# A change to a kernel

A Trainium2 kernel in raw Bass. Each change is traced through the code before it is run; then its result is given, and at the end why.

## The inputs

From the reference program:

~~~python
D_MODEL = 1024
BATCH = 1
SEQ = 512
DEPTH = 1
MIX_WIDTH = D_MODEL
MOBA_WIDTH = MIX_WIDTH // 2
MOBA_HEAD_DIM = 64
MOBA_HEADS = MOBA_WIDTH // MOBA_HEAD_DIM
MOBA_BLOCK = 256
MOBA_TOPK = 3
QUERY_CHUNK = 128
GDN_WIDTH = MIX_WIDTH - MOBA_WIDTH
GDN_HEAD_DIM = 128
GDN_HEADS = GDN_WIDTH // GDN_HEAD_DIM
GDN_CONV = 4
GDN_CHUNK = 64
IN_SPLITS = (MOBA_WIDTH,) * 4 + (GDN_WIDTH,) * 4 + (GDN_HEADS, GDN_HEADS)
IN_WIDTH = sum(IN_SPLITS)
RMS_EPS = 1e-6
NEG_INF = -1e30
A_HEADS = 4
A_DK = 128
A_DV = 128
A_CHUNK = 64
A_QK_W = A_HEADS * A_DK
A_V_W = A_HEADS * A_DV
B_HEADS = 8
B_KV_GROUPS = 2
B_HPG = B_HEADS // B_KV_GROUPS
B_HEAD_DIM = 64
B_Q_W = B_HEADS * B_HEAD_DIM
B_KV_W = B_KV_GROUPS * B_HEAD_DIM
CMP_LEN = 32
CMP_STRIDE = 16
CMP_HIDDEN = 256
SEL_LEN = 64
SEL_TOPK = 16
WINDOW = 512
Q_BLOCK = 128
FORCE_SCORE = 1e4
NEG = -1e30
ROPE_THETA = 500000.0
ROT_DIM = B_HEAD_DIM // 4
D_FF = 4 * D_MODEL
EPS = 1e-6
N_IN = int(sum(IN_SIZES))
def setup_inputs(seed=0):
    out = dict(first_inputs(seed))
    for name, value in second_inputs(seed + 1).items():
        if name != "x":
            out[name + "_2"] = value
    return out
def setup_inputs(seed=0):
    import zlib
    import numpy as np
    out = dict(_drawn_inputs(seed))
    spreads = {}
    factors = {'norm1_g_2': 5.4,
     'lb_param_2': 2.814,
     'hgrn_norm_g_2': 8.0,
     'cmp_pe_k_2': 8.0,
     'cmp_pe_v_2': 38.128,
     'cmp_w1_k_2': 2.87,
     'cmp_w2_k_2': 2.875,
     'norm2_g_2': 14.184,
     'final_g_2': 7.791}
    for name, (base, spread) in spreads.items():
        noise = np.random.default_rng([zlib.crc32(name.encode()), seed]).standard_normal(out[name].shape)
        drawn = base * np.exp(spread * noise) if base else spread * noise
        out[name] = __import__('jax').numpy.asarray(drawn.astype(out[name].dtype))
    for name, factor in factors.items():
        out[name] = (out[name] * factor).astype(out[name].dtype)
    return out
~~~

## The kernel

This version passes the check below. Parts that the changes do not touch are left out, as marked.

~~~python
from contextlib import ExitStack
import numpy as np
import concourse.bass as bass
from concourse import mybir
F32 = mybir.dt.float32
F32R = mybir.dt.float32r
I32 = mybir.dt.int32
ALU = mybir.AluOpType
ACT = mybir.ActivationFunctionType
AX = mybir.AxisListType.X
P = 128
T = 512
NT = T // P
D = 1024
KD = D // P
# ... lines 16 to 18 left out
H1, DH = 8, 64
HG, DG = 4, 128
N_CMP, CMP_C = 31, 32
# ... lines 22 to 68 left out
CONST_COLS, N_CONST = _columns(
    [("ident", P), ("tri", P), ("ones", P), ("future", P), ("rope_swap", P)]
    + [(f"level{s}", P) for s in LEVELS]
    + [("alibi", T), ("causal", T), ("cmp_hide", NT * CMP_C), ("cmp_keep", NT * CMP_C),
# ... lines 73 to 76 left out
def constant_table():
# ... lines 78 to 87 left out
    for g in (0, DH):
# ... lines 89 to 95 left out
    put("alibi", np.where(dist >= 0, 0.5 * dist, BIG))
# ... lines 97 to 103 left out
    d = np.arange(P) % DH
# ... lines 105 to 112 left out
def two_blocks(nc, units, consts, params, x, w_ba, norm_post, final_g, positions, pe_kv, w1_kv, w2_kv, out):
# ... lines 114 to 116 left out
    def sb(name, shape, dtype, at):
        return nc.alloc_sbuf_tensor_at(name, shape, dtype, offset=base + int(at * KB))
    with ctx:
# ... lines 120 to 122 left out
        R = sb("rstd_row", [P, T], F32, 11.5)
# ... lines 124 to 130 left out
        ht_lo = sb("ht_lo", [P, KD, T], F32R, 80)
        def const(name):
            a, b = CONST_COLS[name]
            return C[:, a:b]
        def param(name, k=0, n=1):
            a = PARAM_COLS[name][0] + k
            return PAR[:, a:a + n]
        ident = const("ident")
        PB = sb("feature_major", [P, 20, T], F32, 96)
        PA = sb("token_major", [P, 3, NT, NC], F32, 136)
        V1, Z1, DZ = PA[:, 0], PA[:, 1], PA[:, 2]
        xn = sb("normalized", [P, NT, D], F32, 160)
        wba = sb("w_ba_sb", [P, KD, 8], F32, 176)
        wba_hi = sb("w_ba_hi", [P, KD, P], F32R, 177)
        wba_lo = sb("w_ba_lo", [P, KD, P], F32R, 181)
        ba_row = sb("ba_row", [P, T], F32, 185)
        conv4 = sb("conv_sum", [P, 4, T], F32, 188)
        diag = sb("rstd_diagonal", [P, T], F32, 204)
        KM = sb("gdn_k_tok", [P, HG, NT, DG], F32, 160)
        VM = sb("gdn_v_tok", [P, HG, NT, DG], F32, 168)
        GO = sb("gdn_out", [P, NT, HG, DG], F32, 112)
        g_names = ("KT", "TG", "IB", "EG", "DEC", "AT", "INT", "QD", "KBG", "KDEC", "VB", "U", "TI", "S")
        G = {n: sb(f"gdn_{n}", [P, HG, DG], F32, 176 + 2 * i) for i, n in enumerate(g_names)}
# ... lines 154 to 160 stand in the diff
        alibi = [sb("alibi_even", [P, T], F32, 176), sb("alibi_odd", [P, T], F32, 200)]
        mixed = sb("mixed", [P, NT, D], F32, 96)
        post_w = sb("norm_post_sb", [P, D], F32, 196)
        acc = [nc.alloc_psum_tensor(f"acc{b}", [P, NC], F32) for b in range(4)]
        aux = [nc.alloc_psum_tensor(f"aux{b}", [P, NC], F32) for b in range(4)]
        consts_in, ident_in, params_in = sem("consts_in"), sem("ident_in"), sem("params_in")
        diag_ready, row_summed, row_ready = sem("diag_ready"), sem("row_summed"), sem("row_ready")
        x_in = [sem(f"x_in{q}") for q in range(4)]
        wait_passed = sem("wait_passed")
        small_in = sem("small_in")
        raw_in = [sem(f"raw_in{j}") for j in range(RING)]
        hi_split = sem("hi_split")
        w_split = sem("w_split")
        unit_used = sem("unit_used")
        acc_ready = [sem(f"acc_ready{b}") for b in range(3)]
        acc_out = [sem(f"acc_out{b}") for b in range(4)]
        dve = sem("dve_step")
        flipped = sem("flipped")
        flip_hi = sem("flip_hi")
        flip_lo = sem("flip_lo")
        stored = sem("stored")
        class Steps:
            def __init__(self, eng, semaphore):
# ... lines 184 to 204 left out
        def weight_piece(pe, unit, j, b, k0, hi, lo, slab, first, last, tokens_out):
# ... lines 206 to 210 left out
            for kk in range(2):
                k = k0 + kk
                cols = slice(b * P, (b + 1) * P)
# ... lines 214 to 260 left out
        def opening_slab(pe, unit, slab, tokens_out, count, chunk_ready, rows):
# ... lines 262 to 271 left out
            pe.wait_ge(diag_ready, rows + 1)
            nc.tensor.matmul(aux[0][:], const("ones"), diag[:], start=True, stop=True).then_inc(row_summed, 1)
# ... lines 274 to 299 left out
        def rstd_row(eng, step, rows):
# ... lines 301 to 305 left out
            eng.wait_ge(row_summed, rows + 1)
            nc.vector.tensor_copy(R[:], aux[0][:]).then_inc(row_ready, 1)
            eng.wait_ge(row_ready, rows + 1)
# ... lines 309 to 317 left out
        nmin, psum_, rs8 = small(0, 16), small(48, 16), small(80, 16)
        q_staged = sem("q_staged")
        scored = sem("scored")
        biased = sem("biased")
        probs = sem("probs_ready")
        probs_flipped = sem("probs_flipped")
        probs_out = sem("probs_out")
        weighed = sem("weighed")
        values_used = sem("values_used")
        STEPS = H1 * NT
        MOBA, SELECTED, WINDOW = 0, STEPS, 2 * STEPS
        class Banks:
            def __init__(self, scores, flips, values, q_st, pr, pt):
                self.scores, self.flips, self.values = scores, flips, values
                self.q_st, self.pr, self.pt, self.ring = q_st, pr, pt, len(scores)
                self.lag = max(1, self.ring - 2)
        def attention_on_tensor(pe, first, steps, B, keys, values, fill):
            def scores(n):
                if n >= steps:
                    return
                t = n % NT
                if n % 8 == 0:
                    pe.wait_ge(q_staged, first // 8 + n // 8 + 1)
# ... lines 341 to 348 stand in the diff
                    pe.wait_ge(probs_out, first + n - len(B.flips) + 1)
                for j in range(n % NT + 1):
                    done = nc.tensor.transpose(B.flips[n % len(B.flips)][:, j * P:(j + 1) * P],
                                               B.pr[:, n % B.ring, j * P:(j + 1) * P], ident)
                done.then_inc(probs_flipped, 1)
            def weigh(n):
                t = n % NT
                pe.wait_ge(probs_out, first + n + 1)
                back = min(n, len(B.values) - 1)
                pe.wait_ge(values_used, first + n - back + 1)
                for j in range(t + 1):
                    done = nc.tensor.matmul(B.values[n % len(B.values)][:, :DH],
                                            B.pt[:, n % 2, j * P:(j + 1) * P],
                                            values(n, j), start=j == 0, stop=j == t)
                done.then_inc(weighed, 1)
            for n in range(B.ring - 1):
                scores(n)
            for n in range(steps):
                scores(n + B.ring - 1)
                fill(n)
                flip(n)
                if n:
                    weigh(n - 1)
            weigh(steps - 1)
        def attention_on_scalar(act, first, steps, B, beside):
            def move(n):
                w = (n % NT + 1) * P
                act.wait_ge(probs_flipped, first + n + 1)
                nc.scalar.activation(B.pt[:, n % 2, :w], B.flips[n % len(B.flips)][:, :w],
                                     ACT.Copy).then_inc(probs_out, 1)
            for n in range(steps + B.lag):
                if n < steps:
# ... lines 381 to 384 left out
                    nc.scalar.activation(B.pr[:, n % B.ring, :w], B.pr[:, n % B.ring, :w], ACT.Exp,
                                         scale=-1.0, bias=nmin[:, m:m + 1],
                                         accum_out=psum_[:, m:m + 1]).then_inc(probs, 1)
                if n >= B.lag:
                    move(n - B.lag)
                beside(n)
        def attention_on_vector(eng, first, steps, B, step, stage, bias, gate, result, beside):
            def staged(pair):
                stage(pair, B.q_st[:, pair % 2]).then_inc(q_staged, 1)
            def negate(n):
                w, m = (n % NT + 1) * P, n % 16
                eng.wait_ge(scored, first + n + 2)
                if n >= B.ring:
                    eng.wait_ge(probs_flipped, first + n - B.ring + 1)
                alone(eng)
                nc.vector.tensor_tensor_reduce(
                    out=B.pr[:, n % B.ring, :w], in0=B.scores[n % B.ring][:, :w], in1=bias(n)[:, T - w:],
                    scale=1.0, scalar=3.0e38, op0=ALU.add, op1=ALU.min,
                    accum_out=nmin[:, m:m + 1]).then_inc(biased, 1)
            def finish(n):
                m = n % 16
                eng.wait_ge(probs, first + n + 1)
                step(nc.vector.reciprocal(rs8[:, m:m + 1], psum_[:, m:m + 1]))
                op = ALU.mult
                if gate is not None:
                    op = ALU.add
                    step(nc.vector.tensor_scalar(rs8[:, m:m + 1], rs8[:, m:m + 1], gate(n), None, ALU.mult))
                eng.wait_ge(weighed, first + n + 1)
                nc.vector.scalar_tensor_tensor(out=result(n), in0=B.values[n % len(B.values)][:, :DH],
                                               scalar=rs8[:, m:m + 1], in1=result(n),
                                               op0=ALU.mult, op1=op).then_inc(values_used, 1)
            staged(0)
            staged(1)
            for n in range(steps + B.ring):
                if n < steps:
                    negate(n)
                    if n % 8 == 2 and 8 < n < steps - 8:
                        staged(n // 8 + 1)
                if n >= B.ring:
                    finish(n - B.ring)
# ... lines 425 to 431 stand in the diff
        on = {n: sem(n) for n in names}
        def as_heads(bank):
            return bank[:].rearrange("p (h t) -> p h t", h=HG)
        def tile_of(buf, first, n):
            return buf[:, first:first + HG, bass.ts(n, P)]
        def heads(column):
            return column.rearrange("p (t h) -> p t h", h=HG)
        def spread(column, n):
            return column.unsqueeze(2).to_broadcast([P, HG, n])
        def each_head(table):
            return table.unsqueeze(1).to_broadcast([P, HG, table.shape[1]])
        moba_banks = Banks([aux[0], aux[1], acc[0], acc[1]], [aux[2], acc[2]], [aux[3], acc[3]], q_st1, pr1, pt1)
        PB2 = sb("feature_major_2", [P, 16, T], F32, 96)
        PA2 = sb("token_major_2", [P, 3, NT, NC], F32, 128)
        VH, AG, VSW = PA2[:, 0], PA2[:, 1], PA2[:, 2]
        YB = sb("y_b", [P, NT, NC], F32, 152)
        OA = sb("hgrn_out", [P, NT, HG, DG], F32, 152)
        hn = ("B", "E", "KD0", "KD1", "KT0", "KT1", "QL0", "QL1", "KL0", "KL1", "KTM", "AM", "SS", "SQ")
        HB = {n: sb(f"hgrn_{n}", [P, T], F32, 160 + 2 * i) for i, n in enumerate(hn)}
        LF = sb("hgrn_log_f", [P, HG, T], F32, 144)
        restart = sb("hgrn_restart", [P, T], F32, 188)
# ... lines 453 to 459 stand in the diff
        w2 = sb("cmp_w2", [P, 2, 2, P], F32, 128)
        hid4 = sb("cmp_hidden_4", [P, 2, 2, 4, CMP_C], F32, 130)
        hid = sb("cmp_hidden", [P, 2, 2, 2, CMP_C], F32, 132)
        pe = sb("cmp_positions", [P, 2, 16], F32, 133)
        kcz = sb("cmp_keys", [P, 2, CMP_C], F32, 133.25)
        sg = sb("branch_gates", [P, NT, N_GATE], F32, 133.5)
        vcz = sb("cmp_values", [P, 2, 4, DH], F32, 134)
        lc = sb("cmp_logits", [P, NT, 8, CMP_C], F32, 184)
        pc = sb("cmp_probs", [P, NT, 8, CMP_C], F32, 188)
        pct = sb("cmp_probs_t", [P, NT, 2, P], F32, 192)
        q_st2 = sb("q_staged_2", [P, 2, T], F32, 168)
        pr2 = sb("probs_2", [P, 2, T], F32, 172)
        pt2 = sb("probs_t_2", [P, 2, T], F32, 176)
        branch_banks = Banks([aux[0], aux[1]], [aux[2]], [aux[3]], q_st2, pr2, pt2)
        gate_a = sb("gate_tanh_a", [P, 8, T], F32, 96)
        gate_b = sb("gate_tanh_b", [P, 8, T], F32, 180)
        ya_hi, ya_lo = sb("ya_hi", [P, 4, T], F32R, 120), sb("ya_lo", [P, 4, T], F32R, 196)
        yb_hi, yb_lo = sb("yb_hi", [P, 4, T], F32R, 112), sb("yb_lo", [P, 4, T], F32R, 160)
        mt_hi, mt_lo = sb("mt_hi", [P, KD, T], F32R, 128), sb("mt_lo", [P, KD, T], F32R, 144)
        TM = sb("merged_b", [P, 2, T], F32, 168)
        ff_hi, ff_lo = sb("ff_hi", [P, 16, T], F32R, 96), sb("ff_lo", [P, 16, T], F32R, 128)
        ff_r, ff_s = sb("ff_relu", [P, 4, T], F32, 176), sb("ff_square", [P, 4, T], F32, 184)
        fin_w = sb("final_sb", [P, D], F32, 192)
        c1, c2, h_ss, h_rs = small(16, 4), small(20, 4), small(32, 16), small(48, 16)
        neg_c1, decs = small(28, 4), (small(24, 4), small(12, 4))
        mn16, sm16 = small(64, 16), small(80, 16)
        names2 = ("x2_squares normalized2 lb_in lb_tanh lb_done h_am gate_th h_th h_f h_lf h_b h_exps h_tail h_et "
                 "h_kl h_ktflip h_ktm h_attn h_kv h_states h_o h_oa h_summed rot_ready rot_used roped "
                 "cmp_moved cmp_blocks hid_out hid4_ready cmp_kv cmp_z c_scores c_shift c_exp c_probs "
                 "c_flip c_flip_out c_values c_out sine m_merged mt_hi_s mt_lo_s x3_squares "
                 "normalized3 square_s ffhi_s fflo_s x4_squares final_s trig_in gate_tanh v_scaled g_silu ya_ready hid_zero ").split()
        for n in names2:
            on[n] = sem(n)
        pos_in, fin_in, pe_in, w2_in = sem("pos_in"), sem("fin_in"), sem("pe_in"), sem("w2_in")
        w1_in = [sem(f"w1_in{j}") for j in range(2)]
        w1_used = sem("w1_used")
        CHUNKS = HG_CHUNK
        def chunked(buf):
            return buf[:].rearrange("p (t c s) -> p t c s", c=2, s=CHUNKS)
        ROPED = (12, 13, 14, 8, 9, 10, 11)
        N_ROPED = len(ROPED)
        def rotate(pe, bank, ch):
            nc.tensor.matmul(bank[:], const("rope_swap"), PB2[:, ch], start=True, stop=True)\
                .then_inc(on["rot_ready"], 1)
        def hgrn_head_on_tensor(pe, h, fill):
            KD, KT, QL, KL = (HB[f"{n}{h % 2}"] for n in ("KD", "KT", "QL", "KL"))
# ... lines 506 to 516 left out
            for t in range(NT):
                a, m, z = t * P, t * P + CHUNKS, (t + 1) * P
                qd = PB2[:, h]
# ... lines 520 to 547 left out
        def pe_second(pe):
# ... lines 549 to 589 left out
            for g in range(2):
                for hh in range(2):
                    done = nc.tensor.matmul(aux[3][:, g * DH:(g + 1) * DH], hid4[:, hh, g], w2[:, 1, hh, 0:DH],
# ... lines 593 to 595 left out
            for t in range(NT):
                for c in range(4):
                    o = aux[t // 2][:].rearrange("p (t g c k) -> p t c g k", t=2, g=2, c=4)[:, t % 2, c]
                    done = nc.tensor.matmul(o, PB2[:, 8 + c, t * P:(t + 1) * P], kcz[:], start=True, stop=True)
# ... lines 600 to 603 left out
                pe.wait_ge(on["c_probs"], a + 1)
                for t in range(2):
                    for g in range(2):
                        done = nc.tensor.transpose(aux[2 + a][:, (2 * t + g) * P:(2 * t + g + 1) * P],
                                                   pc[:, 2 * a + t, 4 * g:4 * g + 4], ident)
                done.then_inc(on["c_flip"], 1)
            for t in range(NT):
                pe.wait_ge(on["c_flip_out"], t // 2 + 1)
                if t >= 2:
                    pe.wait_ge(on["c_out"], t - 1)
                for g in range(2):
                    done = nc.tensor.matmul(aux[t % 2][:, g * 256:(g + 1) * 256], pct[:, t, g], vcz[:, g],
                                            start=True, stop=True)
                done.then_inc(on["c_values"], 1)
            pe.wait_ge(on["c_out"], NT)
            gates = [slab_in_pieces(pe, U_GATE + UPS * n, ht_hi, ht_lo, SLAB_GATE + n, False)
                     for n in range(1, GATE_SLABS)]
            halves = [slab_in_pieces(pe, U_BR + 2 * s, ya_hi, ya_lo, SLAB_BR + s, False, units=2) for s in range(2)]
            def branch_fill(n):
                if n < 48:
                    gates[n // 16](1)
                else:
                    halves[(n - 48) // 8](1)
# ... lines 627 to 633 stand in the diff
            with pe.Fori(0, 2) as s:
                weight_slab(pe, s * 2 + (U_BR + 4), yb_hi, yb_lo, s + (SLAB_BR + 2), False, units=2,
                            operand=(flip_lo, FLIP_B))
            weight_slab(pe, U_O2, mt_hi, mt_lo, SLAB_O2, True, operand=(on["mt_lo_s"], 1))
            fill = slab_in_pieces(pe, U_O2 + UPS, mt_hi, mt_lo, SLAB_O2 + 1, True)
            fill(6)
            for k in range(4):
                for t in range(NT):
                    if k == 0:
                        pe.wait_ge(acc_out[t], SLAB_O2 + 1)
                flip_chunk(pe, residual_chunk, k, FLIP3 + k)
            fill(10)
            weight_unit(pe, U_FF, 0, ht_hi, ht_lo, SLAB_FF, False, FLIP3)
            for k in range(4, KD):
                for t in range(NT):
                    if k == 4:
                        pe.wait_ge(acc_out[t], SLAB_O2 + 2)
                flip_chunk(pe, residual_chunk, k, FLIP3 + k)
            for j in range(1, UPS):
                weight_unit(pe, U_FF, j, ht_hi, ht_lo, SLAB_FF, False, FLIP3)
            with pe.Fori(1, FF1_SLABS) as i:
                weight_slab(pe, i * UPS + U_FF, ht_hi, ht_lo, i + SLAB_FF, False)
            for f in range(FF_HALVES):
# ... lines 657 to 663 left out
        def hgrn_exps_on_scalar(act, h):
# ... lines 665 to 667 left out
            nc.scalar.activation(HB["E"][:], HB["B"][:], ACT.Exp).then_inc(on["h_exps"], 1)
            if h >= 2:
                act.wait_ge(on["h_attn"], h - 1)
            nc.scalar.activation(HB[f"KD{h % 2}"][:], HB["B"][:], ACT.Exp, scale=-1.0).then_inc(on["h_exps"], 1)
# ... lines 672 to 683 left out
        def act_second(act):
# ... lines 685 to 693 left out
            nc.scalar.activation(PB2[:, 4:8], PB2[:, 4:8], ACT.Tanh, scale=0.5).then_inc(on["h_th"], 1)
            act.wait_ge(on["h_th"], 1)
            act.wait_ge(on["lb_done"], 1)
            for h in range(HG):
                nc.scalar.activation(LF[:, h], PB2[:, 4 + h], ACT.Ln, scale=c1[:, h:h + 1],
# ... lines 699 to 706 left out
            def move_tokens(kv, ch):
                for g in range(2):
                    src = PB2[g * DH:(g + 1) * DH, ch]
                    act.dma_start(kc2[0:DH, kv, g], src).then_inc(on["cmp_moved"], 16)
                    act.dma_start(kc2[DH:P, kv, g, 0:T - 1], src[:, 1:T]).then_inc(on["cmp_moved"], 16)
            for h in range(HG):
# ... lines 713 to 715 left out
                for b in range(4):
# ... lines 717 to 720 left out
                    else:
                        nc.scalar.activation(PB2[:, h * 4 + (8 + b)], acc[b][:], ACT.Copy).then_inc(acc_out[b], 1)
# ... lines 723 to 736 left out
            for kv in range(2):
# ... lines 738 to 751 left out
                if kv == 0:
                    flip_hi_part(act, ya_hi, 4, FLIP_A, lambda k: param("hgrn_norm"))
            for a in range(2):
                half = slice(2 * a, 2 * a + 2)
                act.wait_ge(on["c_shift"], a + 1)
                nc.scalar.activation(pc[:, half], lc[:, half], ACT.Exp).then_inc(on["c_exp"], 1)
            for a in range(2):
                half = slice(2 * a, 2 * a + 2)
# ... lines 760 to 774 left out
            attention_on_scalar(act, SELECTED, 2 * STEPS, branch_banks, gates_beside)
# ... lines 776 to 802 left out
        def dve_second(eng, step):
# ... lines 804 to 808 left out
            def rotary_tables():
# ... lines 810 to 812 left out
                step(V.tensor_scalar(ang, turns, const("inv_freq"), None, ALU.mult))
# ... lines 814 to 832 left out
            def feature_slab_out(i):
                for b in range(4):
                    wait_bank(eng, b, i + SLAB_B2, i * UPS + (U_B2 + UPS - 1))
                    V.tensor_tensor(PB2[:, i * 4 + b], acc[b][:], R[:], ALU.mult).then_inc(acc_out[b], 1)
# ... lines 837 to 851 left out
            def rotary(bank, n):
# ... lines 853 to 855 left out
                step(V.tensor_tensor(PB2[:, ch], PB2[:, ch], rope[:, 0], ALU.mult))
                eng.wait_ge(on["rot_used"], n + 2)
                V.tensor_tensor(PB2[:, ch], PB2[:, ch], turned, ALU.add).then_inc(on["roped"], 1)
                eng.wait_ge(on["roped"], n + 1)
            def hgrn_gates_on_vector(h):
                B, E, KD, KT, QL, KL = HB["B"], HB["E"], *(HB[f"{n}{h % 2}"] for n in ("KD", "KT", "QL", "KL"))
                q, k, dec = PB2[:, h], PB2[:, 4 + h], decs[h % 2]
# ... lines 863 to 865 left out
                V.tensor_tensor_scan(B[:], restart[:], LF[:, h], 0.0, ALU.mult,
# ... lines 867 to 870 left out
                b8 = B[:].rearrange("p (n s) -> p n s", s=CHUNKS)
# ... lines 872 to 884 left out
                end = slice(CHUNKS - 1, CHUNKS)
# ... lines 886 to 892 left out
            def hgrn_head_on_vector(h):
                one, dec = slice(h, h + 1), decs[h % 2]
# ... lines 895 to 899 left out
                mask = const("tri").bitcast(I32)
# ... lines 901 to 914 left out
                V.tensor_reduce(heads(h_ss)[:, :, one], HB["SQ"][:].rearrange("p (t d) -> p t d", t=NT),
                                AX, ALU.add).then_inc(on["h_summed"], 1)
            hgrn_gates_on_vector(0)
            hgrn_gates_on_vector(1)
            for h in range(HG):
                hgrn_head_on_vector(h)
                if h + 2 < HG:
                    hgrn_gates_on_vector(h + 2)
                if h == 1:
                    eng.wait_ge(on["sine"], 1)
                    for s in range(2):
                        step(V.tensor_tensor(rope[:, s], rope[:, s], R[:], ALU.mult))
                if h == 2:
                    for b in range(4):
                        eng.wait_ge(acc_out[b], SLAB_Q2 + 2)
                    V.tensor_tensor(PB2[:, 15], PB2[:, 15], R[:], ALU.mult).then_inc(on["v_scaled"], 1)
                if h >= 2:
                    for k in range(3):
                        rotary(aux[k], 3 * (h - 2) + k)
            rotary(aux[0], N_ROPED - 1)
            V.memset(hid[:], 0.0).then_inc(on["hid_zero"], 1)
            step(V.memset(kcz[:], 0.0))
# ... lines 937 to 947 stand in the diff
                tokens = kc2[:, kv].rearrange("p g (c l two) -> p l (g c) two", l=8, two=2)[:, :, :, 0]
                for ab in range(2):
                    done = V.tensor_tensor(
                        xc[:, kv, ab].rearrange("p l g c -> p l (g c)"), tokens,
                        pe[:, kv, 8 * ab:8 * ab + 8].unsqueeze(2).to_broadcast([P, 8, 2 * CMP_C]), ALU.add)
                    if ab == 0:
                        step(done)
                done.then_inc(on["cmp_blocks"], 1)
            eng.wait_ge(on["g_silu"], 1)
            for t in range(NT):
                step(V.tensor_tensor(OA[:, t], OA[:, t], spread(h_rs[:, t * HG:(t + 1) * HG], DG), ALU.mult))
                step(V.tensor_tensor(AG[:, t], AG[:, t], OA[:, t].rearrange("p h d -> p (h d)"), ALU.mult))
            V.memset(vcz[:], 0.0).then_inc(on["ya_ready"], 1)
            eng.wait_ge(on["ya_ready"], 1)
            flip_lo_part(eng, ya_hi, ya_lo, 4, FLIP_A, lambda k: param("hgrn_norm"))
            eng.wait_ge(on["hid_out"], 2)
            for hh in range(2):
                done = V.tensor_copy(hid4[:, hh], hid[:, 1, hh].unsqueeze(2).to_broadcast([P, 2, 4, CMP_C]))
                if hh == 0:
                    step(done)
            done.then_inc(on["hid4_ready"], 1)
            eng.wait_ge(on["gate_th"], 1)
            step(V.tensor_scalar(sg[:], sg[:], 0.5, 0.5, ALU.mult, ALU.add))
            eng.wait_ge(on["cmp_kv"], 1)
            for g in range(2):
                rows = slice(g * DH, (g + 1) * DH)
                step(V.tensor_copy(kcz[rows, g], aux[2][rows, g * CMP_C:(g + 1) * CMP_C]))
            for h in range(4):
                rows = slice(h * CMP_C, (h + 1) * CMP_C)
                done = V.tensor_copy(vcz[rows, :, h], aux[3][rows, 0:2 * DH].rearrange("p (g d) -> p g d", g=2))
# ... lines 978 to 980 left out
            def tables_of(name, a):
                table = const(name)[:, 2 * a * CMP_C:2 * (a + 1) * CMP_C].rearrange("p (t c) -> p t c", t=2)
# ... lines 983 to 987 left out
            for a in range(2):
                half = slice(2 * a, 2 * a + 2)
                eng.wait_ge(on["c_scores"], a + 1)
                for t in range(2):
                    step(V.scalar_tensor_tensor(
                        out=lc[:, 2 * a + t], in0=aux[a][:].rearrange("p (t h c) -> p t h c", t=2, h=8)[:, t],
                        scalar=-DH ** -0.5, in1=tables_of("cmp_hide", a)[:, t], op0=ALU.mult, op1=ALU.add))
# ... lines 995 to 997 left out
            for a in range(2):
                half = slice(2 * a, 2 * a + 2)
# ... lines 1000 to 1007 left out
            def scale_gate(n, b, gate, at):
                wait_bank(eng, b, SLAB_GATE + n, U_GATE + UPS * n + UPS - 1)
                V.tensor_tensor(gate[:, at + b], acc[b][:], R[:], ALU.mult).then_inc(acc_out[b], 1)
# ... lines 1011 to 1029 left out
            def branch_gate(n):
                a = branch_head(n) * 3 + 1 + n // STEPS
                return sg[:, n % NT, a:a + 1]
            def branch_result(n):
                a = branch_head(n) * DH
                return YB[:, n % NT, a:a + DH]
            eng.wait_ge(values_used, SELECTED + 1)
            attention_on_vector(eng, SELECTED, 2 * STEPS, branch_banks, step,
                                lambda pair, out: V.tensor_scalar(out, PB2[:, 8 + pair % 4], -DH ** -0.5, None, ALU.mult),
                                lambda n: const("causal"), branch_gate, branch_result, banks_beside)
# ... lines 1040 to 1091 left out
        def sp_rest(sp):
            rows = out.rearrange("(t p) d -> p t d", p=P)
            for t in range(NT):
                sp.wait_ge(on["final_s"], t + 1)
                sp.dma_start(rows[:, t], xn[:, t]).then_inc(stored, 16)
# ... lines 1097 to 1099 left out
        def _(sp):
            rows = x.rearrange("(t p) d -> p t d", p=P)
            def columns_in(q):
                cols = slice(q * 2 * P, (q + 1) * 2 * P)
                sp.dma_start(X[:, :, cols], rows[:, :, cols]).then_inc(x_in[q], 16)
# ... lines 1105 to 1139 left out
        def delta_tile_on_tensor(pe, n, fill):
# ... lines 1141 to 1145 left out
            nc.tensor.matmul(aux[0][:], const("ones"), G["TG"][:], start=True, stop=True)
            nc.tensor.matmul(aux[1][:], const("ones"), G["IB"][:], start=True, stop=True).then_inc(on["row_sums"], 1)
# ... lines 1148 to 1150 left out
            per_head(aux[3], lambda h: G["KT"][:, h],
                     lambda h: PB[:, h, bass.ts(n, P)]).then_inc(on["qk_ready"], 1)
# ... lines 1153 to 1191 left out
        def _(pe):
            for count in (*acc_ready, scored):
# ... lines 1194 to 1208 left out
            fill(2)
            pe.wait_ge(on["ba_row_out"], 1)
            for t in range(NT):
                done = nc.tensor.transpose(aux[3][:, t * 8:(t + 1) * 8], ba_row[0:8, t * P:(t + 1) * P],
                                           ident[0:8, 0:8])
            done.then_inc(on["ba_flipped"], 1)
            for n in range(12):
                fill(1)
                pe.wait_ge(on["conv_silu"], n + 2)
                if n >= 2:
                    pe.wait_ge(on["g_copy"], n - 1)
                for t in range(NT):
                    done = nc.tensor.transpose(aux[n % 2][:, t * P:(t + 1) * P],
                                               PB[:, n, t * P:(t + 1) * P], ident)
                done.then_inc(on["g_flip"], 1)
            pe.wait_ge(on["gate_sums"], 1)
            nc.tensor.matmul(aux[2][:, 0:16], const("tri"), gcol, start=True, stop=True)
            nc.tensor.matmul(aux[2][:, 16:32], const("ones"), gcol, start=True,
                             stop=True).then_inc(on["gate_cols"], 1)
            fill(2)
            pe.wait_ge(on["gate_done"], 1)
            for by_token in (False, True):
# ... lines 1231 to 1240 stand in the diff
            flip_on_tensor(pe, lambda t, k: PA[:, 1 + k // 4, t, (k % 4) * P:(k % 4 + 1) * P], KD, FLIP_MIXED)
            with pe.Fori(0, O1_SLABS) as i:
                weight_slab(pe, i * UPS + U_O1, ht_hi, ht_lo, i + SLAB_O1, True, operand=(flip_lo, FLIP_MIXED))
            pe_second(pe)
        def delta_tile_on_scalar(act, n):
            act.wait_ge(on["row_sums"], n + 1)
            nc.scalar.activation(G["EG"][:], aux[0][:], ACT.Exp).then_inc(on["e_ready"], 1)
            act.wait_ge(on["dec_in"], n + 1)
            nc.scalar.activation(G["DEC"][:], G["DEC"][:], ACT.Exp).then_inc(on["dec_ready"], 1)
            act.wait_ge(on["t0"], n + 1)
            nc.scalar.activation(G["TI"][:], aux[0][:], ACT.Copy).then_inc(on["t0_out"], 1)
            for m in range(6):
                act.wait_ge(on["x_ready"], n * 6 + m + 1)
                nc.scalar.activation(G["XS"][:], aux[1][:], ACT.Copy).then_inc(on["x_out"], 1)
            act.wait_ge(on["wt_ready"], n + 1)
            nc.scalar.activation(G["WN"][:], aux[0][:], ACT.Copy, scale=-1.0).then_inc(on["wn_out"], 1)
            act.wait_ge(on["vn_ready"], n + 1)
            nc.scalar.activation(G["VN"][:], aux[1][:], ACT.Copy).then_inc(on["vn_out"], 1)
        @block.scalar
        def _(act):
            for count in (*acc_out, on["conv_silu"]):
                act.sem_inc(count, 1)
# ... lines 1263 to 1269 left out
            with act.Fori(0, D1_SLABS) as i:
                for b in range(4):
                    act.wait_ge(on["conv_done"], i * 4 + (b + 1))
                    alone(act)
                    nc.scalar.activation(PB[:, i * 4 + b], conv4[:, b], ACT.Silu).then_inc(on["conv_silu"], 1)
# ... lines 1275 to 1282 left out
            nc.scalar.activation(t32[:, 16:32], t32[:, 0:16], ACT.Ln, bias=1.0).then_inc(on["sp_log"], 1)
            for n in range(12):
                act.wait_ge(on["g_flip"], n + 1)
                if n < 8:
                    act.wait_ge(on["g_reduced"], n + 1)
                if n < 4:
                    nc.scalar.activation(sq[:], aux[n % 2][:], ACT.Square).then_inc(on["g_copy"], 1)
                elif n < 8:
                    nc.scalar.activation(sq[:], aux[n % 2][:], ACT.Square).then_inc(on["g_square"], 1)
                    nc.scalar.activation(KM[:, n - 4], aux[n % 2][:], ACT.Copy).then_inc(on["g_copy"], 1)
                else:
                    nc.scalar.activation(VM[:, n - 8], aux[n % 2][:], ACT.Copy).then_inc(on["g_copy"], 1)
# ... lines 1295 to 1302 left out
            for by_token in (False, True):
                with act.Fori(2 * by_token, 2 * by_token + 2) as n:
                    delta_tile_on_scalar(act, n)
                    for b in range(4):
# ... lines 1307 to 1310 left out
                        else:
                            nc.scalar.activation(PB[:, n * 4 + (12 + b)], acc[b][:], ACT.Copy).then_inc(acc_out[b], 1)
# ... lines 1313 to 1319 left out
            attention_on_scalar(act, MOBA, STEPS, moba_banks, lambda n: None)
# ... lines 1321 to 1329 left out
        def _(eng):
            step = Steps(eng, dve)
            for count in (values_used, on["g_reduced"], on["o_out"], on["rot_used"], on["h_summed"],
# ... lines 1333 to 1352 left out
            for i in step.loop(3, 12):
                for b in range(4):
                    wait_bank(eng, b, i + SLAB_D1, i * UPS + (U_D1 + UPS - 1))
                    V.tensor_tensor(PB[:, i * 4 + b], acc[b][:], R[:], ALU.mult).then_inc(acc_out[b], 1)
                for b in range(4):
                    eng.wait_ge(acc_out[b], i + (SLAB_D1 + 1))
                    if b == 0:
                        eng.wait_ge(on["conv_silu"], i * 4 + 1)
                    src = PB[:, i * 4 + b]
# ... lines 1362 to 1367 left out
                    V.scalar_tensor_tensor(out=conv4[:, b, 3:], in0=src[:, :T - 3], scalar=taps[:, 0:1],
                                           in1=conv4[:, b, 3:], op0=ALU.mult,
                                           op1=ALU.add).then_inc(on["conv_done"], 1)
# ... lines 1371 to 1378 left out
            eng.wait_ge(on["sp_log"], 1)
# ... lines 1380 to 1383 left out
            V.scalar_tensor_tensor(out=heads(gcol), in0=heads(gcol), scalar=-1.0,
                                   in1=nega.unsqueeze(1).to_broadcast([P, NT, HG]), op0=ALU.mult,
                                   op1=ALU.mult).then_inc(on["gate_sums"], 1)
            def prepare_tile(n):
                four = bass.ts(n, HG)
                step(V.tensor_tensor(G["TG"][:], each_head(const("tri")), spread(gcol[:, four], P), ALU.mult))
                step(V.tensor_copy(G["KT"][:], tile_of(PB, 4, n)))
# ... lines 1391 to 1393 left out
            for n in range(8):
                eng.wait_ge(on["g_copy"] if n < 4 else on["g_square"], n + 1 if n < 4 else n - 3)
                V.tensor_reduce(sums[:, n // 4, :, n % 4], sq[:], AX, ALU.add).then_inc(on["g_reduced"], 1)
            eng.wait_ge(on["g_reduced"], 9)
# ... lines 1398 to 1402 left out
            eng.wait_ge(on["g_copy"], 12)
# ... lines 1404 to 1412 left out
            def delta_tile_on_vector(n, beside, after_solved, last):
# ... lines 1414 to 1418 left out
                V.tensor_tensor(G["DEC"][:], G["DEC"][:], each_head(const("future")),
                                ALU.add).then_inc(on["dec_in"], 1)
                step(V.tensor_tensor(G["QD"][:], tile_of(PB, 0, n), G["EG"][:], ALU.mult))
# ... lines 1422 to 1425 left out
                step(V.tensor_tensor(G["MA0"][:], G["AT"][:], each_head(const("level1")), ALU.mult))
                V.tensor_tensor(G["U"][:], each_head(ident), G["MA0"][:], ALU.subtract).then_inc(on["u0"], 1)
                def mask_level(m):
                    V.tensor_tensor(G[f"MA{(m + 1) % 2}"][:], G["AT"][:], each_head(const(f"level{LEVELS[m + 1]}")),
# ... lines 1430 to 1435 left out
                for m in range(5):
                    eng.wait_ge(on["tx_ready"], n * 11 + 2 * m + 1)
                    V.tensor_tensor(G["TI"][:], G["TI"][:], as_heads(aux[2]), ALU.subtract).then_inc(on["merged"], 1)
                    eng.wait_ge(on["tx_ready"], n * 11 + 2 * m + 2)
                    V.tensor_tensor(G["U"][:], G["U"][:], as_heads(aux[3]), ALU.subtract).then_inc(on["merged"], 1)
                    if m < 4:
                        mask_level(m + 2)
                    if m == 0:
                        step(V.tensor_tensor(G["KBG"][:], KM[:, :, n], spread(c_kbg[:, four], DG), ALU.mult))
                    if m == 1:
                        step(V.tensor_tensor(G["KDEC"][:], KM[:, :, n], spread(c_kdec[:, four], DG), ALU.mult))
                    if m == 2:
                        step(V.tensor_tensor(G["VB"][:], VM[:, :, n], spread(beta[:, four], DG), ALU.mult))
                    beside(m)
                eng.wait_ge(on["tx_ready"], n * 11 + 11)
                V.tensor_tensor(G["U"][:], G["U"][:], as_heads(aux[3]), ALU.subtract).then_inc(on["solved"], 1)
                after_solved(n)
                eng.wait_ge(on["o_ready"], n + 1)
                if not last:
                    step(V.tensor_tensor(G["S"][:], G["S"][:], spread(egl[:, four], DG), ALU.mult))
                    step(V.tensor_tensor(G["S"][:], G["S"][:], as_heads(aux[3]), ALU.add))
                V.tensor_tensor(GO[:, n], as_heads(aux[2]), spread(c_rq[:, four], DG),
# ... lines 1458 to 1480 stand in the diff
                    return
                t = n // 8
                if n % 8 == 1:
                    step(V.tensor_tensor(GO[:, t], GO[:, t], spread(go_rs[:, t * HG:(t + 1) * HG], DG), ALU.mult))
                if n % 8 == 5:
                    V.tensor_tensor(DZ[:, t], DZ[:, t], GO[:, t].rearrange("p h d -> p (h d)"),
                                    ALU.mult).then_inc(on["go_done"], 1)
                if n % NT == NT - 1:
                    bias = alibi[n // NT % 2]
                    eng.wait_ge(biased, MOBA + n + 1)
                    step(V.tensor_scalar(bias[:], bias[:], 0.25, None, ALU.mult))
            attention_on_vector(eng, MOBA, STEPS, moba_banks, step,
                                lambda pair, out: V.scalar_tensor_tensor(out=out, in0=PB[:, 12 + pair], scalar=-DH ** -0.5,
                                                                         in1=R[:], op0=ALU.mult, op1=ALU.mult),
                                lambda n: alibi[n // NT % 2], None,
                                lambda n: Z1[:, n % NT, n // NT * DH:(n // NT + 1) * DH], beside)
            flip_lo_part(eng, ht_hi, ht_lo, KD, FLIP_MIXED, lambda k: param("gdn_norm") if k >= 4 else 1.0)
            eng.wait_ge(post_in, 16)
            for n in range(O1_SLABS):
                cols = slice(n * NC, (n + 1) * NC)
                for b in range(4):
                    eng.wait_ge(on["mixed_squares"], 4 * n + b + 1)
                    V.tensor_tensor(mixed[:, b, cols], acc[b][:], post_w[:, cols], ALU.mult)\
# ... lines 1504 to 1518 left out
def kernel(**inputs):
# ... lines 1520 to 1523 left out
    q2 = w2[:, 2048:2560].reshape(D, 2, 4, DH).transpose(0, 2, 1, 3).reshape(D, NC)
# ... lines 1525 to 1536 left out
    for f in range(FF_HALVES):
        half = slice(f * FF // 2, (f + 1) * FF // 2)
# ... lines 1539 to 1555 left out
    w2c = np.stack([a["cmp_w2_k_2"][0], a["cmp_w2_v_2"][0]]).reshape(2, 2, P, DH).transpose(2, 0, 1, 3)
# ... lines 1557 to 1577 left out
~~~

## The check

Each version is built for the chip and then run in the instruction-level simulator with its race detector on. The run must end, and the outputs must be finite and agree with the reference within bounds. A version can fail by a data race, a semaphore race, a deadlock, NaN or inf, wrong values, a read of memory that it has not written, or a refusal by the build. The simulator fills memory that was never written with NaN and refuses most reads of bytes that still belong to an earlier tile. The race detector takes semaphore waits and drains, with what follows from them, as order. Queue order serves between TensorE's matmuls and transposes, except in the row-tile case below; on another engine it does not order a compute instruction's write after an earlier compute instruction's read, whatever the distance. It also counts as data races, when nothing orders them, two engines on one PSUM bank and 32-partition quadrant, reads included; two matmuls from different row tiles of one tiling mode into one bank and quadrant; and two Pool instructions in which different Q7 cores both read or both write the same 16 partitions, the cores being counted from each operand's start partition. A wait on an engine's compute instruction covers its earlier compute instructions. Most reads of SBUF or PSUM bytes last written under another tensor's name are refused, padding included.

## Change 1, to the kernel above

~~~diff
--- before.py
+++ after.py
@@ -154,7 +154,7 @@
         sq = sb("gdn_squares", [P, NT, DG], F32, 204)
         G["VN"] = sb("gdn_new_values", [P, HG, DG], F32, 204)
         G["MA0"], G["MA1"], G["XS"], G["WN"] = G["TG"], G["IB"], G["EG"], G["DEC"]
-        kz = sb("k_padded", [P, 4, 2, T], F32, 96)
+        keys1 = sb("keys_scaled", [P, 4, T], F32, 96)
         q_st1 = sb("q_staged", [P, 2, T], F32, 192)
         pr1 = sb("probs", [P, 4, T], F32, 180)
         pt1 = sb("probs_t", [P, 2, T], F32, 188)
@@ -341,8 +341,9 @@
                 if n >= B.ring:
                     pe.wait_ge(biased, first + n - B.ring + 1)
                 w = (t + 1) * P
-                nc.tensor.matmul(B.scores[n % B.ring][:, :w], B.q_st[:, n // 8 % 2, t * P:(t + 1) * P],
-                                 keys(n)[:, :w], start=True, stop=True).then_inc(scored, 1)
+                rows = slice(n // NT % 2 * DH, n // NT % 2 * DH + DH)
+                nc.tensor.matmul(B.scores[n % B.ring][:, :w], B.q_st[rows, n // 8 % 2, t * P:(t + 1) * P],
+                                 keys(n)[rows, :w], start=True, stop=True).then_inc(scored, 1)
             def flip(n):
                 pe.wait_ge(probs, first + n + 1)
                 if n >= len(B.flips):
@@ -425,7 +426,7 @@
                 beside(n)
         post_in = sem("post_in")
         names = ("x_squares normalized ba_split ba_product ba_row_out ba_flipped ba_tanh ba_in ba_exps "
-                 "sp_log conv_done conv_silu k_padded g_flip g_copy g_square g_reduced gate_sums "
+                 "sp_log conv_done conv_silu keys_ready g_flip g_copy g_square g_reduced gate_sums "
                  "gate_cols gate_exps gate_done tg_ready row_sums qk_ready e_ready dec_in dec_ready u0 "
                  "t0 t0_out masked merged x_ready x_out tx_ready solved wt_ready wn_out vn_ready vn_out "
                  "o_ready o_out o_square z_silu mixed_squares post_done go_done ").split()
@@ -453,7 +454,6 @@
         rope = sb("rope_tables", [P, 2, T], F32, 190)
         rope_t = sb("rope_temp", [P, 2, T], F32, 194)
         pos = sb("positions_sb", [P, T], I32, 202)
-        kz2 = sb("k_padded_2", [P, 2, 2, T], F32, 160)
         kc2 = sb("cmp_tokens", [P, 2, 2, T], F32, 198)
         xc = sb("cmp_blocks", [P, 2, 2, 8, 2, CMP_C], F32, 176)
         w1 = sb("cmp_w1", [P, 2, 8, 256], F32, 96)
@@ -627,7 +627,7 @@
             def branch_values(n, j):
                 a = n // STEPS * P + n // NT % 2 * DH
                 return VSW[:, j, a:a + DH]
-            attention_on_tensor(pe, SELECTED, 2 * STEPS, branch_banks, lambda n: kz2[:, n // STEPS, n // NT % 2],
+            attention_on_tensor(pe, SELECTED, 2 * STEPS, branch_banks, lambda n: PB2[:, 13 + n // STEPS],
                                 branch_values, branch_fill)
             pe.wait_ge(values_used, WINDOW + STEPS + 1)
             flip_on_tensor(pe, lambda t, k: YB[:, t, k * P:(k + 1) * P], 4, FLIP_B)
@@ -937,11 +937,6 @@
             eng.wait_ge(on["h_summed"], HG + 1)
             step(V.tensor_scalar(h_ss, h_ss, 1.0 / DG, EPS, ALU.mult, ALU.add))
             rsqrt(step, h_ss, h_rs, t32[:, 0:16])
-            step(V.memset(kz2[:], 0.0))
-            for s in range(2):
-                for g in range(2):
-                    rows = slice(g * DH, (g + 1) * DH)
-                    step(V.tensor_copy(kz2[rows, s, g], PB2[rows, 13 + s]))
             eng.wait_ge(pe_in, 16)
             eng.wait_ge(on["cmp_moved"], 16 * 8)
             for kv in range(2):
@@ -1231,10 +1226,10 @@
                 with pe.Fori(2 * by_token, 2 * by_token + 2) as n:
                     fill = slab_in_pieces(pe, n * UPS + U_Q1, ht_hi, ht_lo, n + SLAB_Q1, by_token)
                     delta_tile_on_tensor(pe, n, fill)
-            pe.wait_ge(on["k_padded"], 1)
+            pe.wait_ge(on["keys_ready"], 1)
             for b in range(4):
                 pe.wait_ge(acc_out[b], SLAB_O1)
-            attention_on_tensor(pe, MOBA, STEPS, moba_banks, lambda n: kz[:, n // 8, n // NT % 2],
+            attention_on_tensor(pe, MOBA, STEPS, moba_banks, lambda n: keys1[:, n // 8],
                                 lambda n, j: V1[:, j, n // NT * DH:(n // NT + 1) * DH], lambda n: None)
             pe.wait_ge(on["go_done"], NT)
             pe.wait_ge(values_used, MOBA + STEPS + 1)
@@ -1458,23 +1453,20 @@
                                 ALU.mult).then_inc(on["o_out"], 1)
                 eng.wait_ge(on["o_square"], n + 1)
                 step(V.tensor_reduce(go_ss[:, four], G["AT"][:], AX, ALU.add))
-            def pad_keys(m):
+            def scale_keys(m):
                 if m < 4:
-                    step(V.memset(kz[:, m], 0.0))
-                    for h in range(2):
-                        rows = slice(h * DH, (h + 1) * DH)
-                        step(V.tensor_tensor(kz[rows, m, h], PB[rows, 16 + m], R[rows], ALU.mult))
+                    step(V.tensor_tensor(keys1[:, m], PB[:, 16 + m], R[:], ALU.mult))
             for n in step.loop(NT - 1, 15):
                 delta_tile_on_vector(n, lambda m: None, lambda n: prepare_tile(n + 1), False)
             for b in range(4):
                 eng.wait_ge(acc_out[b], SLAB_Q1 + 2)
             def make_alibi(n):
                 step(V.tensor_copy(alibi[0][:], const("alibi")))
-                V.tensor_scalar(alibi[1][:], const("alibi"), 0.5, None, ALU.mult).then_inc(on["k_padded"], 1)
-            delta_tile_on_vector(NT - 1, pad_keys, make_alibi, True)
+                V.tensor_scalar(alibi[1][:], const("alibi"), 0.5, None, ALU.mult).then_inc(on["keys_ready"], 1)
+            delta_tile_on_vector(NT - 1, scale_keys, make_alibi, True)
             step(V.tensor_scalar(go_ss, go_ss, 1.0 / DG, EPS, ALU.mult, ALU.add))
             rsqrt(step, go_ss, go_rs, t32[:, 0:16])
-            eng.wait_ge(on["k_padded"], 1)
+            eng.wait_ge(on["keys_ready"], 1)
             eng.wait_ge(on["z_silu"], 1)
             def beside(n):
                 if n >= STEPS:
~~~

### Trace

1. The diff, in order.
   - `kz` ([P,4,2,T] at 96) becomes `keys1` ([P,4,T] at 96).
   - The score matmul slices `q_st` and the keys to 64 `rows`.
   - The semaphore `k_padded` is renamed `keys_ready`.
   - `kz2` (at 160) goes.
   - The branch attention reads keys from `PB2[:, 13 + n // STEPS]`.
   - The vector memset and four copies into `kz2` go.
   - The tensor engine waits on `keys_ready`, and MOBA reads `keys1[:, n // 8]`.
   - `pad_keys` becomes `scale_keys`, one multiply per m; the increment in `make_alibi` and the vector wait are renamed.

2. Is the 64-row product equal to the padded one? MOBA has STEPS = 32 and NT = 4. Step n = 0 has rows 0:64 and pair 0; n = 4 has rows 64:128 and pair 0; n = 13 has head 3, rows 64:128, pair 1; n = 31 has head 7, rows 64:128, pair 3. The old `kz[:, n // 8, n // NT % 2]` was zero outside exactly those rows, so the dropped products were zeros. Both operands start at partition 0 or both at 64, which the Trainium skill's TensorE page allows as row-tile starts. The output remains [128, w] with w at most 512, which is one bank. The arithmetic is preserved.

3. Do the two row tiles meet in one PSUM bank? With ring 4, score 4 (rows 64:128) reuses aux[0] after score 0 (rows 0:64). It waits `biased` at 0 + 4 - 4 + 1 = 1, posted by `negate(0)`, which itself waited `scored` for score 0. With ring 2 in the branches, score 4 reuses aux[0] after score 2 and waits `biased` >= first + 3, posted by `negate(2)`. At n = 63, `biased` >= first + 62 covers score 61. The initial scores follow full-height matmuls, and the branch ones also follow `pe.wait_ge(on["c_out"], NT)`. Scores 3 and 4 lie in different banks for MOBA (acc[1], aux[0]) and for the branches (aux[1], aux[0]). The `biased` wait closes the bank question. As for `scored`, the TensorE page says matmuls finish in program order, so its count still names the right score.

4. `keys1`: who writes it, and over what? It takes 4 × 2 KiB = 8 KiB, 96 to 104, on PB chunks 0 to 3. `scale_keys(m)` runs as `beside(m)` for m = 0..3 in the last tile and fills all four chunks with full 128 partitions; m = 4 does nothing. Its source `PB[:, 16 + m]` lies at 128 to 136, outside its destination. PB chunks 16..19 come from act's copies, and the vector waits `acc_out[b] >= SLAB_Q1 + 2` before the last tile. The last reads of PB chunks 0..3 are the vector's QD multiply, ahead in the tile with a step, and the tensor engine's `qk_ready` matmul, issued before the `tx_ready` matmuls that the vector waits on. A wait on an engine's compute instruction covers its earlier compute instructions. The new write touches a subset of what `kz` touched.

5. `keys_ready`: the one increment is in `make_alibi`, called as `after_solved` once m = 0..4 are done. The tensor engine waits for 1, and so does the vector. The rename is in the `names` string, so `on["keys_ready"]` exists, and no printed use of `k_padded` remains. The count is 1 on all sides, as before.

6. The branch keys: whose bytes are these at attention time? `PB2 = sb("feature_major_2", [P, 16, T], F32, 96)` gives 2 KiB a chunk: chunk 8 at 112, chunk 12 at 120, chunk 13 at 122 to 124, chunk 14 at 124 to 126. Other names over that range include `ya_hi = sb("ya_hi", [P, 4, T], F32R, 120)`, 8 KiB, 120 to 128. Its piece 1 is exactly 122 to 124 and piece 2 exactly 124 to 126. Both new key chunks lie under it.

7. When is `ya_hi` written? In `act_second`, inside `for kv in range(2)`, the line is `flip_hi_part(act, ya_hi, 4, FLIP_A, ...)` at kv == 0. It precedes the loop with `nc.scalar.activation(pc[:, half], lc[:, half], ACT.Exp).then_inc(on["c_exp"], 1)`, which precedes `attention_on_scalar(act, SELECTED, ...)`. The vector also reads it in `flip_lo_part(eng, ya_hi, ya_lo, 4, FLIP_A, ...)` before the `hid_out` wait and the compressed scores. The body of `flip_hi_part` is left out, but its arguments name `ya_hi` with 4 pieces, and `slab_in_pieces(pe, U_BR + 2 * s, ya_hi, ya_lo, ...)` later uses it as the operand with contents intact.

8. Could the tensor engine read the keys before that write? Its first branch score follows `pe.wait_ge(on["c_out"], NT)`. That depends on `c_values`, hence `c_flip`, which waits `c_probs`, which needs the exponentials act issued after its flip part. So the write comes first and is ordered; this is not a race. The removed copies took PB2 chunks 13 and 14 into 160 before `ya_ready`, ahead of the overwrite, and nothing printed restores those chunks later.

9. Trips: n = 0 reads `PB2[0:64, 13, :128]`, now `ya_hi` piece 1; n = 31 reads the same chunk at rows 64:128; n = 32..63 read chunk 14, now piece 2. The queries in chunks 8 to 11 lie at 112 to 120, below `ya_hi`, and `gate_a` ends at 112, so only the keys are hit. `yb_hi` at 112 comes after attention. The first score matmul therefore reads bytes last written under the name `ya_hi`, which the check refuses. Were it let through, selected and window scores would use flipped HGRN output as keys.

10. Does removing the `kz2` writes lose an order? They were vector steps with no semaphore beyond the step counter. The rotary writes precede on the same engine and end in a `roped` wait, so the later `ya_ready` still covers them before `ya_hi` is written. No earlier race shows.

11. Weighing: the row slicing, banks and MOBA keys hold. The branch key read of PB2 chunks 13 and 14 falls on every schedule onto bytes that belong to `ya_hi`. The forecast is a refused read of another tensor's data at the first selected-branch score; wrong values would follow only if it were not refused.

Verdict before the run: it reads memory that it has not written, or goes out of bounds (chance of passing: 3 in 100).

### Result

The version read memory that it had not written, or went out of bounds.

~~~text
RuntimeError: Attempt to read data for sbuf tensor feature_major_2_95 (id: 52) accessed memory that's potentially conflicting with
  - ya_hi_136 (line 118, 
~~~

## Trying a fix

Steps 6 to 9 found it: the message's `feature_major_2` is `PB2`, whose chunks 13 and 14 lie under `ya_hi`; line 118 is only the allocation, and the text is cut there. Repair: an unpadded copy at 160, taken before `ya_ready`. MOBA's `keys1` needs none.

~~~diff
--- before.py
+++ after.py
@@ -455,4 +455,5 @@
         rope_t = sb("rope_temp", [P, 2, T], F32, 194)
         pos = sb("positions_sb", [P, T], I32, 202)
+        keys2 = sb("keys_roped_2", [P, 2, T], F32, 160)
         kc2 = sb("cmp_tokens", [P, 2, 2, T], F32, 198)
         xc = sb("cmp_blocks", [P, 2, 2, 8, 2, CMP_C], F32, 176)
@@ -628,5 +629,5 @@
                 a = n // STEPS * P + n // NT % 2 * DH
                 return VSW[:, j, a:a + DH]
-            attention_on_tensor(pe, SELECTED, 2 * STEPS, branch_banks, lambda n: PB2[:, 13 + n // STEPS],
+            attention_on_tensor(pe, SELECTED, 2 * STEPS, branch_banks, lambda n: keys2[:, n // STEPS],
                                 branch_values, branch_fill)
             pe.wait_ge(values_used, WINDOW + STEPS + 1)
@@ -938,4 +939,5 @@
             step(V.tensor_scalar(h_ss, h_ss, 1.0 / DG, EPS, ALU.mult, ALU.add))
             rsqrt(step, h_ss, h_rs, t32[:, 0:16])
+            step(V.tensor_copy(keys2[:], PB2[:, 13:15]))
             eng.wait_ge(pe_in, 16)
             eng.wait_ge(on["cmp_moved"], 16 * 8)
~~~

The copy fills 160 to 164, half of the old `kz2` range, at the same place in the vector's program, so earlier uses of those bytes are ordered as before; `yb_lo` comes only after attention. The `c_out` wait orders the copy before the scores. The remaining risk is order between the two 64-row tiles, but the `biased` wait of step 3 stands before each score that reuses a bank. Chance of passing: 88 in 100.

The patched version passed the check.

The run confirms that the branch scores pass when they read a copy whose bytes survive; the patched version was not run on a chip. The patch cures the fault. It gives up reading `PB2` in place, one copy replacing a memset and four; the row slices and unpadded keys stay. That the `c_out` wait orders the copy rests on left-out lines; `q_staged`, posted later by the same engine, shows it in print.

## Why change 1 failed

The deciding rule, that most reads of bytes last written under another tensor's name are refused, comes from the check. In the passing kernel, `step(V.tensor_copy(kz2[rows, s, g], PB2[rows, 13 + s]))` moved the keys to 160 in time, so the overlap was harmless. A chip has no such refusal, but by the code's own layout the keys are physically overwritten, so it would score with HGRN output: wrong values, not run.

The trace in hindsight. The forecast was right, and steps 6 and 7 decided it. Step 8 rests partly on left-out lines: who posts `c_probs` after `c_exp`, and the body of `flip_hi_part`; the message fits the order it gives. The patched version, which keeps the 64-row slices, passed, so the questions of steps 3 to 5 about banks, `keys1` and `keys_ready` are settled for the simulator.

To carry over. When a change deletes a staging copy and reads the source buffer directly, list every buffer placed over the source's bytes and check that none can be written between the source's last write and its new last read.
